# A change to a kernel

A Trainium2 kernel in Tile. Each change is traced through the code before it is run; then its result is given, and at the end why.

## The inputs

From the reference program:

~~~python
D_MODEL = 1024
BATCH = 1
SEQ = 512
DEPTH = 2
CHUNK = 64
N_A_LAYERS = DEPTH // 2
N_B_LAYERS = DEPTH - N_A_LAYERS
HEAD_DIM = 64
N_MIX_HEADS = (3 * D_MODEL // 4) // HEAD_DIM
D_MIX = N_MIX_HEADS * HEAD_DIM
N_MEM_HEADS = 4
D_MEMQ = D_MODEL - D_MIX
N_MEM = 256
LORA_W = 64
LORA_A = 64
LORA_V = 32
LORA_G = 128
LN_X_EPS = 64e-5
RMS_EPS = 1e-6
LEFT_CHUNKS = 8
BAND = (LEFT_CHUNKS + 1) * CHUNK
PAD_LEN = LEFT_CHUNKS * CHUNK
REL_CLIP = 256
REL_TABLE = CHUNK + REL_CLIP
D_FF = 256 * ((8 * D_MODEL // 3 + 255) // 256)
CONV_W = 3
kernel_name = 'hybrid_rwkv7_chunkattn_yoco_mem'
~~~

The reference program's inputs, by name, type and shape:

~~~text
x: float32 [1, 512, 1024]
mem: float32 [1, 256, 1024]
mem_norm: float32 [1024]
ln1: float32 [2, 1024]
ln2: float32 [2, 1024]
w_out: float32 [2, 1024, 1024]
w_mem_kv: float32 [2, 1024, 512]
ffn_in: float32 [2, 1024, 5632]
ffn_conv: float32 [2, 3, 2816]
ffn_conv_b: float32 [2, 2816]
ffn_out: float32 [2, 2816, 1024]
a_w_in: float32 [1, 1024, 2560]
a_mu_rkv: float32 [1, 3, 768]
a_mu_x: float32 [1, 3, 1024]
a_w0: float32 [1, 768]
a_w1: float32 [1, 1024, 64]
a_w2: float32 [1, 64, 768]
a_a0: float32 [1, 768]
a_a1: float32 [1, 1024, 64]
a_a2: float32 [1, 64, 768]
a_g1: float32 [1, 1024, 128]
a_g2: float32 [1, 128, 768]
a_k_k: float32 [1, 768]
a_k_a: float32 [1, 768]
a_r_k: float32 [1, 12, 64]
a_lnx_w: float32 [1, 768]
a_lnx_b: float32 [1, 768]
a_mu_v: float32 [0, 1024]
a_v0: float32 [0, 768]
a_v1: float32 [0, 1024, 32]
a_v2: float32 [0, 32, 768]
ln_kv: float32 [1024]
w_kv: float32 [1024, 1536]
b_w_in: float32 [1, 1024, 1024]
b_rel: float32 [1, 12, 320]
ln_f: float32 [1024]
~~~

## The kernel

This version passes the check below. Parts that the changes do not touch are left out, as marked.

~~~python
import math
from contextlib import ExitStack
import numpy as np
import concourse.bass as bass
import concourse.tile as tile
from concourse import mybir
from concourse._compat import with_exitstack
F32 = mybir.dt.float32
F32R = mybir.dt.float32r
AF = mybir.ActivationFunctionType
ALU = mybir.AluOpType
AX = mybir.AxisListType
I32 = mybir.dt.int32
PSUM = bass.MemoryType.PSUM
P = 128
S = 512
KD = 8
NPAIR = 6
NFF = 22
NMEM = 256
NCH = 8
RMS_EPS = 1e-6
LN_X_EPS = 64e-5
_VEC = [
# ... lines 25 to 33 left out
VOFF = {}
# ... lines 35 to 38 left out
NVEC = _o
_CST = [("ident", 128), ("ones_d", 2), ("blk1", 128), ("blkc", 128), ("hs1", 2), ("hsm", 2),
        ("m1", 128), ("i64", 64), ("x0", 128)]
COFF = {}
# ... lines 43 to 46 left out
NCST = _o
# ... lines 48 to 50 left out
    def put(name, a):
        o, n = COFF[name]
        c[:, o:o + n] = a
    i = np.arange(P)
    same = (i[:, None] // 64) == (i[None, :] // 64)
# ... lines 56 to 94 left out
def trunk_kernel(ctx, tc, A, out):
    nc = tc.nc
    PE, V, SC, GP = nc.tensor, nc.vector, nc.scalar, nc.gpsimd
    cp = ctx.enter_context(tc.tile_pool(name="cp", bufs=1))
    wp = ctx.enter_context(tc.tile_pool(name="wp", bufs=3))
    dp = ctx.enter_context(tc.tile_pool(name="dp", bufs=1, space=bass.MemoryType.DRAM))
    banks = {}
    def open_banks(stack, **n):
        for k, b in n.items():
            banks[k] = stack.enter_context(tc.tile_pool(name="ps" + k, bufs=b, space=PSUM))
    open_banks(ctx, D=2)
    cst = cp.tile([P, NCST], F32, name="cst")
    vec = cp.tile([P, NVEC], F32, name="vec")
    r1h = cp.tile([P, KD, S], F32R, name="r1h", tag="r1h")
    r1l = cp.tile([P, KD, S], F32R, name="r1l", tag="r1l")
    acc = cp.tile([P, S], F32, name="acc")
    rho = cp.tile([P, S], F32, name="rho")
    rc = cp.tile([P, 4], F32, name="rc")
    def C(name, lo=0, n=None):
        o, w = COFF[name]
        return cst[:, o + lo:o + lo + (w if n is None else n)]
    def Vc(name, i):
        return vec[:, VOFF[name][0] + i:VOFF[name][0] + i + 1]
    def ps_d(shape=(P, S)):
        return banks["D"].tile(list(shape), F32, name="psd", tag="psd")
    def ps_s(shape=(P, S)):
        return banks["S"].tile(list(shape), F32, name="pss", tag="pss")
    def ps_l(shape=(P, S)):
        return banks["L"].tile(list(shape), F32, name="psl", tag="psl")
    def ps_f():
        return banks["F"].tile([P, S], F32, name="psf", tag="psf")
    def ups():
        return ps_s((P, 8, 64))
    def open_tmp(stack, n):
        banks["tmp"] = stack.enter_context(tc.tile_pool(name="ep", bufs=n))
    def tmp(dt=F32, shape=(P, S)):
        return banks["tmp"].tile(list(shape), dt, name="tmp", tag="tmp")
    lo_on = [0]
    def split_w(raw, n, src=None):
        hi = wp.tile([P, 1024], F32R, name="whi", tag="whi")
        lo = wp.tile([P, 1024], F32R, name="wlo", tag="wlo")
        SC.copy(hi[:, :n], raw)
        if src is not None:
            SC.activation(lo[:, :n], raw, AF.Copy, scale=-1.0)
            GP.dma_start(lo[:, :n], src, accum_op=ALU.add)
        else:
            V.tensor_tensor(lo[:, :n], raw, hi[:, :n], op=ALU.subtract)
        return hi, lo
    def load_w(src, n=1024, lo=None):
        raw = wp.tile([P, 1024], F32, name="wraw", tag="wraw", bufs=2)
        nc.sync.dma_start(raw[:, :n], src)
        return split_w(raw[:, :n], n, src if (lo_on[0] if lo is None else lo) else None)
    def mm3(ps, wh, wl, ah, al, start, stop):
        PE.matmul(ps, wh, ah, start=start, stop=False)
        PE.matmul(ps, wh, al, start=False, stop=False)
        PE.matmul(ps, wl, ah, start=False, stop=stop)
    K8 = list(range(8))
    dense_at = [None]
    def behind_dense():
        return tc.issue_after(dense_at[0].ins)
    def dense(ps, units, act, order=None, start=True, stop=True):
# ... lines 156 to 168 left out
    def run(g):
        for y in g:
            assert not callable(y) or y()
    def pair_of(h_, l_):
        return lambda k: (h_[:, k], l_[:, k])
    def split_to(h_, l_, src):
        SC.copy(h_, src)
        V.tensor_tensor(l_, src, h_, op=ALU.subtract)
    def rsqrt_small(pool, a, n):
        r = pool.tile([P, 8], F32, name="rsq", tag="rsq")
        q = pool.tile([P, 8], F32, name="rsq2", tag="rsq2")
        V.tensor_scalar(r[:, :n].bitcast(I32), a.bitcast(I32), -0.5, 1597463007.0, op0=ALU.mult, op1=ALU.add)
        for _ in range(3):
            V.tensor_tensor(q[:, :n], r[:, :n], r[:, :n], op=ALU.mult)
            V.scalar_tensor_tensor(q[:, :n], q[:, :n], -0.5, a, op0=ALU.mult, op1=ALU.mult)
            V.scalar_tensor_tensor(r[:, :n], q[:, :n], 1.5, r[:, :n], op0=ALU.add, op1=ALU.mult)
        return r
    def norm_tile(src, m, gain, h_, l_):
        sq = acc if m == 0 else tmp()
        SC.activation(sq[:], src, AF.Square)
        if m:
            V.tensor_tensor(acc[:], acc[:], sq[:], op=ALU.add)
        if gain is not None:
            scaled_split(src, m, gain, h_, l_)
    def scaled_split(src, m, gain, h_, l_):
        return (SC.activation(h_[:, m], src, AF.Copy, scale=Vc(gain, m)),
                V.scalar_tensor_tensor(l_[:, m], src, Vc(gain, m), h_[:, m], op0=ALU.mult, op1=ALU.subtract))
    norm_at = [None]
    def norm_steps(acc_, rho_, n=4, rc_=None, tied=False):
        if tied:
            yield 0, 3000
        ps = ps_s()
# ... lines 201 to 203 left out
        a = cp.tile([P, 8], F32, name="rha", tag="rha")
# ... lines 205 to 216 left out
    def norm_rho(*args):
        run(norm_steps(*args))
    def mem_attention(l, score, cost, dst, pr_tile, pt_tile):
        prs, pts = {}, {}
        def rows(f, hh):
            st = cp.tile([P, 16], F32, name="mst", tag="mst", bufs=2)
# ... lines 223 to 239 left out
        def turn(f, hh):
            for kt in range(2):
                ps = ps_s()
                for qt in range(4):
                    o = (qt % 2) * 256 + kt * P
                    PE.transpose(ps[:, qt * P:(qt + 1) * P], prs[f, hh, qt // 2][:, o:o + P], C("ident"))
                yield 430
                t_ = pts[f, hh, kt] = pt_tile(f, hh, kt)
                SC.copy(t_, ps[:])
        def values(f):
            pso = ps_s()
            for kt in range(2):
                for hh in range(2):
                    hs = slice(hh * 64, hh * 64 + 64)
                    PE.matmul(pso[hs, :], vm[l][:, kt, (f * 2 + hh) * 64:(f * 2 + hh + 1) * 64], pts[f, hh, kt],
                              start=kt == 0, stop=kt == 1)
            yield 1720
            dst(f, pso)
# ... lines 258 to 267 left out
    def mem_cost(score):
        return 2 * (2 * (2 * score + 2 * 430) + 1720)
    def out_ahead(l, act, order, n, pre):
        for m in range(n):
            w = load_w(A["w_out"][l, m])
            ps = ps_d()
            pre.append((w, ps))
            yield from dense(ps[:], [(w, K8)], act, order=order, stop=False)
    def out_proj(l, act, gain, h_, l_, xT, order, pre=(), done=()):
        for m in range(KD):
            if m < len(pre):
                w, ps = pre[m]
                run(dense(ps[:], [(w, K8)], act, order=[k for k in order if k not in done], start=False))
            else:
                w = load_w(A["w_out"][l, m])
                ps = ps_f() if m in (2, 3) else ps_d()
                run(dense(ps[:], [(w, K8)], act, order=order))
            V.tensor_tensor(xT[:, m], xT[:, m], ps[:], op=ALU.add)
            norm_tile(xT[:, m], m, gain, h_, l_)
    PLAIN_RAW, BY_SEVEN = 6, (6, 7, 8, 10, 11, 12, 14, 15, 16, 18, 19)
    T1, T3, T2, T4 = range(4)
    def normed(k4, l, hp, xT, Nh, Nl, Mh, Ml):
# ... lines 290 to 295 left out
        su = hp.tile([P, 7, S], F32, name="raw", tag="raw", bufs=2)[:].rearrange("p a s -> p (a s)")[:, 0:1024]
        s_ = [su[:, i * 256:(i + 1) * 256] for i in range(4)]
        V.tensor_tensor(s_[T1], q(1), q(0), op=ALU.subtract)
        V.tensor_tensor(s_[T3], q(1), q(3), op=ALU.subtract)
        V.tensor_tensor(s_[T2], q(3), s_[T1], op=ALU.subtract)
        V.tensor_tensor(s_[T4], q(2), s_[T2], op=ALU.subtract)
        split_to(*(t[:, 2 * k4:2 * k4 + 2].rearrange("p a s -> p (a s)") for t in (Mh, Ml)), su)
    def ffn(l, hp, U, M, N, new_u, xT, after, last=None):
        (Uh, Ul), (Mh, Ml), (Nh, Nl) = U, M, N
        sp = hp.tile([P, 7, S], F32, name="sp", tag="sp")
        hid32 = {j: sp[:, j] for j in range(6)}
        def conv(g, j):
            c = tmp()
            SC.activation(c[:], g, AF.Identity, scale=Vc(f"cw2_{l}", j), bias=Vc(f"cb_{l}", j))
            conv_rest(c, g, j)
            return c
        def conv_rest(c, g, j):
            V.scalar_tensor_tensor(c[:, 1:S], g[:, 0:S - 1], Vc(f"cw1_{l}", j), c[:, 1:S], op0=ALU.mult, op1=ALU.add)
            V.scalar_tensor_tensor(c[:, 2:S], g[:, 0:S - 2], Vc(f"cw0_{l}", j), c[:, 2:S], op0=ALU.mult, op1=ALU.add)
            SC.activation(c[:], c[:], AF.Gelu)
# ... lines 316 to 332 left out
        XN = lambda k0, h: [tuple(t[:, k0 + k, h * 256:h * 256 + 256] for t in (Nh, Nl)) for k in range(4)]
        XT = lambda i: [tuple(t[:, 2 * k + i // 2, i % 2 * 256:i % 2 * 256 + 256] for t in (Mh, Ml)) for k in range(4)]
        def prod(ps, w, x):
            (wh, wl), o = w
            for k in range(4):
                for n in range(2):
                    PE.matmul(ps, wh[:, o + k * P:o + k * P + P], x[k][n], start=k == n == 0, stop=False)
            for k in range(4):
                PE.matmul(ps, wl[:, o + k * P:o + k * P + P], x[k][0], start=False, stop=k == 3)
        def seven(j):
            raw = hp.tile([P, 7, S], F32, name="raw", tag="raw", bufs=2)
# ... lines 344 to 374 left out
        hid = {}
        def halves(j, h, lo):
            hid[j] = h, lo
            split_to(h, lo, hid32[j])
# ... lines 379 to 385 left out
        for j in range(PLAIN_RAW, NFF):
# ... lines 387 to 390 left out
            if j == NFF - 2:
                hl = [hp.tile([P, 7, S], F32R, name="hl", tag="raw", bufs=2) for _ in range(2)]
# ... lines 393 to 397 left out
        sl = hp.tile([P, 7, S], F32R, name="sl", tag="sp")
# ... lines 399 to 412 left out
    HS = (top, bot)
# ... lines 414 to 416 left out
    lp = actx.enter_context(tc.tile_pool(name="lp", bufs=1))
    kmT0 = lp.tile([P, 2, NMEM], F32, name="kmT0")
    vm0 = lp.tile([P, 2, 256], F32, name="vm0")
    vm = {0: vm0}
    kv1 = dp.tile([2, P, 2, 256], F32, name="kv1", tag="kv1")
    gsh = lp.tile([P, S], F32R, name="gsh")
    gsl = lp.tile([P, S], F32R, name="gsl")
    zw = lp.tile([P, S], F32R, name="zw")
    E = lp.tile([P, NCH, 65], F32, name="E")
    Tt3 = lp.tile([P, 3, NCH, 64], F32, name="Tt3")
    Tts = [Tt3[:, n_] for n_ in range(3)]
    om = lp.tile([P, 18], F32, name="om")
    blk1 = lp.tile([P, P], F32R, name="blk1")
    zs = lp.tile([P, S], F32R, name="zs")
    kneg = lp.tile([P, 6], F32, name="kneg")
    oka, kah = (lp.tile([P, 6], F32, name=n_) for n_ in ("oka", "kah"))
    aw0h = lp.tile([P, 12], F32, name="aw0h")
    Xs = [lp.tile([P, 8, 16], F32, name="Xs" + "ab"[n_]) for n_ in range(2)]
    kp = actx.enter_context(tc.tile_pool(name="kp", bufs=1))
    def kt_(name, shape=(P, S), bufs=None, dt=F32):
        if bufs is None:
            return kp.tile(list(shape), dt, name=name, tag=name)
        return kp.tile(list(shape), dt, name=name, tag=name, bufs=bufs)
    def flat(t, n):
        return t[:].rearrange("p a b c -> p (a b c)").rearrange("p (m s) -> p m s", m=n)
    def bc8(ap):
        return ap.unsqueeze(1).to_broadcast([P, 8, 64])
    def lora_load(idx):
        raw = wp.tile([P, 1024], F32, name="wraw", tag="wraw", bufs=2)
        nc.sync.dma_start(raw[:], A["lora"][idx])
        return raw
# ... lines 448 to 451 left out
    lraw = wp.tile([P, 1024], F32, name="wraw", tag="wraw", bufs=2)
# ... lines 453 to 458 left out
    kraw = wp.tile([P, 1024], F32, name="wraw", tag="wraw", bufs=2)
# ... lines 460 to 464 left out
    for _ in range(6):
# ... lines 466 to 472 left out
    mrc = lp.tile([P, 4], F32, name="mrc")
    def lora_split(idx, raw, parts=1):
        hi, lo = zip(*((wp.tile([P, 1024], F32R, name="whi", tag="whi"), wp.tile([P, 1024], F32R, name="wlo", tag="wlo"))
# ... lines 476 to 480 left out
        for k in range(0, 8, n):
            s = slice(k * P, (k + n) * P)
            SC.copy(hi[0][:, s], raw[:, s])
            yield
            for nm, f0, f1 in ([("mux_w", 0, 64), ("mux_a", 64, 128)] if idx == 0 else [("mux_g", 0, 128)]):
                o = VOFF[nm][0] + k
                V.tensor_tensor(m3[:, k:k + n, f0:f1], r3[:, k:k + n, f0:f1],
                                vec[:, o:o + n].unsqueeze(2).to_broadcast([P, n, f1 - f0]), op=ALU.mult)
            SC.copy(hi[1][:, s], mraw[:, s])
            yield
        V.tensor_tensor(lo[0][:], raw[:], hi[0][:], op=ALU.subtract)
        V.tensor_tensor(lo[1][:], mraw, hi[1][:], op=ALU.subtract)
        yield list(zip(hi, lo))
    ls = lora_split(0, lraw, 2)
    for m in range(KD):
# ... lines 496 to 523 left out
        two = dense(pa[:], [(w, K8)], hact), dense(pb[:], [(wm, K8)], hact)
# ... lines 525 to 542 left out
    def mem_kv():
        for l in range(2):
# ... lines 545 to 551 left out
            for u in range(2):
                wh, wl = load_w(A["w_memv"][l, u])
                for j in range(4):
                    k = u * 4 + j
                    for t in range(2):
                        ws = slice(j * 256, (j + 1) * 256)
                        ts = slice(t * P, (t + 1) * P)
                        pt = ps[t][:, :256]
                        PE.matmul(pt, mh[:, k, ts], wh[:, ws], start=k == 0, stop=False)
# ... lines 561 to 568 left out
    MEMKV_COST = 2 * (16 * 648 + 8 * 650) + 600
    def c3(ap):
        return ap.rearrange("p (c t) -> p c t", c=NCH)
    I64 = COFF["i64"][0]
    def head_rsqrt(sq, sel, fix, bank, tied=False):
        ps = bank()
# ... lines 575 to 581 left out
        bc = tmp()
        V.tensor_copy(bc[:].rearrange("p (g c) -> p g c", c=64), r[:].unsqueeze(2).to_broadcast([P, 8, 64]))
        pt = bank()
        for t in range(4):
            PE.transpose(pt[:, t * P:(t + 1) * P], bc[:, t * P:(t + 1) * P], C("ident"))
        yield pt
    U = [(c, h, HS[h], HS[1 - h]) for c in range(NCH) for h in range(2)]
    MC = 16 * 80
    d2s = [dp.tile([2, 8, 2, 4, NCH, 32], F32, name="d2" + "ab"[n_], tag="d2" + "ab"[n_]) for n_ in range(2)]
    def prepare(i, T):
        weight = lambda j: load_w(A["wA"][i * 3 + j], lo=i > 1 or (i == 1 and j == 2))
        if i:
            T["w"] = weight(1)
        wa = kt_("wa", (P, 2, P))
        for h in range(2):
            nc.sync.dma_start(wa[HS[h]], A["wa2"][i].rearrange("p (a f) -> p a f", a=2))
        wah = kt_("wah", (P, 2, P), dt=F32R)
        wal = kt_("wal", (P, 2, P), dt=F32R)
        split_to(wah[:], wal[:], wa[:])
        pz = ps_s()
        pa = ps_s()
        PE.matmul(pz[:], wah[:, 0], zw[:], start=True, stop=False)
        PE.matmul(pa[:], wah[:, 1], zs[:], start=True, stop=False)
# ... lines 605 to 612 left out
        def proj(j, nm, nxt):
            w = T.pop("w")
            if nxt is not None:
                T["w"] = weight(nxt)
            ps = ps_d()
            yield from dense(ps[:], [(w, K8)], hact)
            p_ = tmp()
            V.tensor_tensor(p_[:], ps[:], rho[:], op=ALU.mult)
            d = kt_("v", bufs=2) if nm == "v" else kt_("krv", bufs=2)
            SC.activation(d[:], p_[:], AF.Copy, scale=om[:, j * 6 + i:j * 6 + i + 1])
            V.scalar_tensor_tensor(d[:, 1:S], p_[:, 0:S - 1], Vc("mu_" + nm, i), d[:, 1:S], op0=ALU.mult, op1=ALU.add)
            T[nm] = d
        dE = kt_("dE", (P, NCH), bufs=3)
        Ei = kt_("Ei")
        KB = kt_("KB", (P, NCH, 3, 64), bufs=2)
        AR = kt_("AR", (P, NCH, 2, 64), bufs=2)
        Tt = Tts[i % 3]
        bon = kt_("bon", bufs=3)
        kn = kt_("kn")
        kh = kt_("kh")
        def decay():
            cum = tmp()
            V.tensor_tensor_scan(cum[:], acc[:], sig[:], 0.0, op0=ALU.mult, op1=ALU.add)
            SC.activation(E[:, :, 1:65], c3(cum[:]), AF.Exp, scale=-math.exp(-0.5))
            SC.copy(dE[:], E[:, :, 64])
            SC.activation(Ei[:], cum[:], AF.Exp, scale=math.exp(-0.5))
            yield 0
        def keys():
# ... lines 641 to 643 left out
            SC.activation(sq[:], kn[:], AF.Square)
            hr = head_rsqrt(sq, "hs1", lambda o, p: V.tensor_scalar(o, p, 1e-24, None, op0=ALU.max), ps_s, i < NPAIR - 1)
            yield next(hr)
            pr_ = next(hr)
            V.tensor_tensor(kn[:], kn[:], pr_[:], op=ALU.mult)
            V.tensor_tensor(AR[:, :, 0, :], c3(kn[:]), E[:, :, 0:64], op=ALU.mult)
            b = tmp()
            V.scalar_tensor_tensor(b[:], th[:], 1.0, kn[:], op0=ALU.add, op1=ALU.mult)
            V.scalar_tensor_tensor(KB[:, :, 1, :], c3(b[:]), -0.5, c3(Ei[:]), op0=ALU.mult, op1=ALU.mult)
            f = tmp()
            SC.activation(f[:], th[:], AF.Identity, scale=kah[:, i:i + 1], bias=oka[:, i:i + 1])
            V.tensor_tensor(kh[:], k[:], f[:], op=ALU.mult)
            T["keys"] = V.tensor_tensor(KB[:, :, 0, :], c3(kh[:]), c3(Ei[:]), op=ALU.mult)
            yield 430
            psl = ups()
            for c, h, ap, vp in U:
                pe = PE.matmul(psl[ap, c], AR[ap, c, 0], KB[ap, c, 1], start=True, stop=True)
            Lc = kt_("Lc", (P, NCH, 32), bufs=2)
            d1 = dp.tile([2, 4, NCH, 16, 16], F32, name="d1", tag="d1", bufs=2)
            for u in range(4):
                rw = slice(u * 32, u * 32 + 32)
                SC.copy(Lc[rw], psl[rw, :, u % 2 * 32:u % 2 * 32 + 32])
                for b_ in range(2):
                    o = u * 32 + b_ * 16
                    nc.sync.dma_start(d1[b_, u].rearrange("c i s -> i c s"), Lc[o:o + 16, :, b_ * 16:b_ * 16 + 16])
            T["scores"] = pe, SC.copy(KB[:, :, 2, :], KB[:, :, 0, :])
            Lr = kt_("Lr", (P, 16, 16))
            for g in range(2):
# ... lines 672 to 675 left out
            for q in range(15):
                k, n = q // 2 + 1, 15 - q
                L1 = Lr[:, q + 1:, q:q + 1]
                if q == 0:
                    u = kt_("Xu", (P, 120))
                    uv = u[:].rearrange("p (m i) -> p m i", i=15)
                    V.tensor_tensor(uv, L1.rearrange("p i o -> p o i").to_broadcast([P, 8, 15]),
                                    X0[:, :, 0:1].to_broadcast([P, 8, 15]), op=ALU.mult)
                    V.tensor_tensor(X[:, :, 1:], X0[:, :, 1:], uv, op=ALU.add)
                    continue
# ... lines 686 to 691 left out
                uv = u[:, 0:k * n].rearrange("p (m i) -> p m i", i=n)
                V.tensor_tensor(uv, L1.rearrange("p i o -> p o i").to_broadcast([P, k, n]),
                                X[:, 0:k, q:q + 1].to_broadcast([P, k, n]), op=ALU.mult)
                V.tensor_tensor(X[:, 0:k, q + 1:], X[:, 0:k, q + 1:], uv, op=ALU.add)
            d2 = d2s[i % 2]
# ... lines 697 to 704 left out
            T.update(Lc=Lc, Tc=Tc)
            yield MC
        def bonus():
            r = T["r"]
            V.tensor_tensor(AR[:, :, 1, :], c3(r[:]), E[:, :, 1:65], op=ALU.mult)
            rk = tmp()
            V.scalar_tensor_tensor(rk[:], r[:], Vc("r_k", i), kh[:], op0=ALU.mult, op1=ALU.mult)
            rkh, rkl = tmp(F32R), tmp(F32R)
            split_to(rkh[:], rkl[:], rk[:])
            yield 0
            pb = ps_s()
            PE.matmul(pb[:], blk1[:], rkh[:], start=True, stop=False)
            PE.matmul(pb[:], blk1[:], rkl[:], start=False, stop=True)
# ... lines 718 to 721 left out
        at = {1: decay(), n0: kk, n0 + 3: kk, n0 + 6: kk, n0 + 8: bo}
# ... lines 723 to 730 left out
        V.tensor_tensor(bon[:], T["pb"][:], T["v"][:], op=ALU.mult)
        T.update(KB=KB, AR=AR, dE=dE, bon=bon, Tt=Tt)
    PREP_COST = 24 * 648 + 860 + 700 + 430 + MC + 430
    def front(i, T, nxt=None):
        v, KB, AR, Tt, Lc, Tc = c3(T["v"][:]), T["KB"], T["AR"], T["Tt"], T["Lc"], T["Tc"]
        ML = kt_("ML", (P, 2, NCH, 192), bufs=2)
        for c4 in range(2):
            ps = [ps_s((P, 4, 128)) for _ in range(2)]
            for c in range(4):
                cc = c4 * 4 + c
                for h in range(2):
                    PE.matmul(ps[h][:, c], KB[HS[h], cc, 1 - h:3 - h].rearrange("p s t -> p (s t)"),
                              AR[HS[h], cc].rearrange("p s t -> p (s t)"), start=True, stop=True)
            for h in range(2):
                V.tensor_tensor(ML[:, h, c4 * 4:c4 * 4 + 4, 0:128], ps[h][:],
                                C("m1").unsqueeze(1).to_broadcast([P, 4, 128]), op=ALU.mult)
            yield 1000
        Rq = kt_("Rq", (P, 8, 64), bufs=2)
        SC.copy(Rq[:], AR[:, :, 1, :])
        VT = kt_("VT", (P, 3, NCH, 64), bufs=2)
        def rows_kb():
            ps = [ups(), ups()]
            for c in range(8):
                for h in range(2):
                    PE.transpose(ps[h][:, c], KB[HS[h], c, 1 - h:3 - h].rearrange("p s t -> p (s t)"),
                                 cst[HS[h], I64:I64 + 64])
            for h in range(2):
                SC.copy(ML[:, h, :, 128:192], ps[h][:])
        def rows_av():
            ps = [ups(), ups()]
            for c in range(8):
                for h in range(2):
                    PE.matmul(ps[h][HS[h], c], AR[HS[h], c, 0], cst[HS[h], I64:I64 + 64], start=True, stop=True)
                for h in range(2):
                    PE.matmul(ps[h][HS[1 - h], c], v[HS[h], c], C("blkc", h * 64, 64)[HS[h]], start=True, stop=True)
            for h in range(2):
                SC.copy(VT[:, h], ps[h][:])
        rows_av()
        yield 1000
        rows_kb()
# ... lines 771 to 775 left out
        def tied():
            order = ExitStack()
            for ins in (dense_at[0],) if nxt is None else (nxt["keys"], *nxt["scores"]):
                order.enter_context(tc.issue_after(ins.ins))
            return order
# ... lines 781 to 783 left out
        if nxt is None:
            tc.keep_in_program_order(tn)
        ps = ps_s((P, 8, 16))
        for c2 in range(0, 8, 2):
            with tied():
                for c in (c2, c2 + 1):
                    for u in range(4):
                        rw = slice(u * 32, u * 32 + 32)
                        PE.matmul(ps[rw, c], Lc[rw, c], Tc[rw, c, 16:32], start=True, stop=True,
                                  tile_position=(u * 32, u * 32))
            if c2 < 6:
                yield 200
        Y = kt_("Y", (P, NCH, 16))
        with tied():
            SC.copy(Y[:], ps[:])
            for u in range(4):
                rw = slice(u * 32, u * 32 + 32)
                tt = SC.copy(Tt[rw, :, u % 2 * 32:u % 2 * 32 + 32], Tc[rw])
                if nxt is None and u == 0:
                    tc.keep_in_program_order(tt)
        yield 200, 600
        ps = ps_s((P, 8, 16))
        for c in range(8):
            for u in range(4):
                rw = slice(u * 32, u * 32 + 16)
                PE.matmul(ps[rw, c], Tn[rw, c, 0:16], Y[rw, c], start=True, stop=True, tile_position=(u * 32, u * 32))
            if c in (1, 3, 5):
                yield 200
        for u in range(4):
            rw = slice(u * 32, u * 32 + 16)
            SC.copy(Tt[rw, :, u % 2 * 32 + 16:u % 2 * 32 + 32], ps[rw])
        yield 200
        T.update(Rq=Rq, ML=ML, VT=VT)
    FRONT_COST = 2 * 1000 + 1000 + 3 * 800
    def own_tiles():
        return (kt_("W", (P, 8, 64)), kt_("MQ", (P, 8, 128)), kt_("X", (P, 8, 32)), kt_("Tl", (P, NCH, 32)),
                kt_("g2h", (P, P), dt=F32R), kt_("g2l", (P, P), dt=F32R), ps_l)
    def other_tiles():
        ar = kt_("AR", (P, NCH, 2, 64), bufs=2)[:].rearrange("p c s t -> p (c s t)")
        part = lambda o, n: ar[:, o:o + 8 * n].rearrange("p (c t) -> p c t", c=8)
        mq = kt_("KB", (P, NCH, 3, 64), bufs=2)[:].rearrange("p c s t -> p (c s t)")[:, 0:1024]
        mq = mq.rearrange("p (c t) -> p c t", c=8)
        g = kt_("Lr", (P, 2, P), dt=F32R)
        return part(0, 64), mq, part(512, 32), part(768, 32), g[:, 0], g[:, 1], ps_d
    def back(i, T, dst, tiles=own_tiles, go=None):
        Rq, dE, bon, ML, VT, Tt = (T[n] for n in ("Rq", "dE", "bon", "ML", "VT", "Tt"))
        W, MQ, X5, Tl, g2h, g2l, bank = tiles()
        for lo in (slice(0, 32), slice(64, 96)):
            V.transpose(Tl[lo], Tt[lo, :, 0:32])
        ps = ups()
        for c, h, ap, vp in U:
            lo, hi_ = slice(h * 64, h * 64 + 32), slice(h * 64 + 32, h * 64 + 64)
            PE.matmul(ps[hi_, c, 0:32], ML[lo, h, c, 32:64], Tl[lo, c], start=True, stop=True,
                      tile_position=(h * 64, h * 64 + 32))
        for h in range(2):
            hi_ = slice(h * 64 + 32, h * 64 + 64)
            SC.copy(X5[hi_], ps[hi_, :, 0:32])
        yield 650
        ps = ups()
        for c, h, ap, vp in U:
            PE.matmul(ps[ap, c], ML[vp, h, c, 0:64], VT[vp, h, c], start=True, stop=True)
        SC.copy(VT[:, 2], ps[:])
        yield MC
        ps = ups()
        for c, h, ap, vp in U:
            lo, hi_ = slice(h * 64, h * 64 + 32), slice(h * 64 + 32, h * 64 + 64)
            PE.matmul(ps[lo, c, 0:32], X5[hi_, c], Tt[hi_, c, 32:64], start=True, stop=True,
                      tile_position=(h * 64 + 32, h * 64))
        for h in range(2):
            lo = slice(h * 64, h * 64 + 32)
            SC.copy(Tt[lo, :, 32:64], ps[lo, :, 0:32])
        yield 650, 400
        for c4 in (slice(0, 4), slice(4, 8)):
            ps = ps_s((P, 4, 2, 64))
            for c in range(c4.start, c4.stop):
                for h in range(2):
                    PE.matmul(ps[HS[h], c % 4], Tt[HS[h], c], VT[HS[h], h:3:2 - h, c], start=True, stop=True)
            SC.copy(W[:, c4], ps[:, :, 0])
            for h in range(2):
                SC.copy(VT[HS[h], h, c4], ps[HS[h], :, 1])
            yield 1100
        G, St = VT[:, 2], W
        yield 0, 300
        for c4 in (slice(0, 4), slice(4, 8)):
            ps = ps_s((P, 4, 128))
            for c in range(c4.start, c4.stop):
                for h in range(2):
                    PE.matmul(ps[HS[h], c % 4], W[HS[h], c], ML[HS[h], h, c, 64:192], start=True, stop=True)
            V.tensor_tensor(MQ[:, c4, 64:128], ps[:, :, 64:128], C("i64").unsqueeze(1).to_broadcast([P, 4, 64]), op=ALU.add)
            V.tensor_tensor(MQ[:, c4, 0:64], ps[:, :, 0:64], Rq[:, c4], op=ALU.add)
            yield 1100
        g2 = tmp(F32, (P, P))
        nc.sync.dma_start(g2, A["g2"][i])
        psg = ups()
        for c, h, ap, vp in U:
            PE.matmul(psg[ap, c], ML[:, h, c, 128:192], VT[:, h, c], start=True, stop=True)
        V.tensor_tensor(G, psg[:], dE[:].unsqueeze(2).to_broadcast([P, NCH, 64]), op=ALU.mult)
        SC.copy(St[:, 1], G[:, 0])
        yield MC
        psc = bank((P, 8, 64))
        psy = bank((P, 8, 64))
        for c in range(8):
            for h in range(2):
                PE.matmul(psy[HS[h], c], VT[:, h, c], ML[:, h, c, 64:128], start=c == 0, stop=False)
        yield 1700
        for c in range(8):
            if 0 < c < 7:
                for h in range(2):
                    PE.matmul(psc[HS[h], c], MQ[HS[h], c, 64:128], St[HS[h], c], start=True, stop=True)
                V.scalar_tensor_tensor(St[:, c + 1], psc[:, c], dE[:, c:c + 1], G[:, c], op0=ALU.mult, op1=ALU.add)
                yield 150
            if c:
                for h in range(2):
                    PE.matmul(psy[HS[h], c], St[HS[h], c], MQ[HS[h], c, 0:64], start=False, stop=c == 7)
                yield 150, (600 if c < 7 else 0)
        yc = tmp()
        SC.copy(yc[:], psy[:].rearrange("p c t -> p (c t)"))
        T["state"] = True
        sq = tmp()
# ... lines 903 to 905 left out
        yield 0, 1700
        hr = head_rsqrt(sq, "hsm", lambda o, p: V.tensor_scalar(o, p, LN_X_EPS, None, op0=ALU.add), ps_s)
        yield next(hr)
        pr_ = next(hr)
# ... lines 910 to 915 left out
        V.tensor_tensor(yc[:], yc[:], bon[:], op=ALU.add)
        dst(i, yc, pg)
        yield 1080
    BACK_COST = 2 * 650 + 2 * MC + 4 * 1100 + 1700 + 6 * 150 + 7 * 150 + 700 + 1080
    mixd = dp.tile([4, P, S], F32, name="mixd", tag="mixd")
    def dst_mix(i, yc, pg):
        V.tensor_tensor(yc[:], yc[:], pg[:], op=ALU.mult)
        if i < 4:
            nc.sync.dma_start(mixd[i], yc[:])
        else:
            split_to(r1h[:, i], r1l[:, i], yc[:])
    def q_mem(src, act, qm):
        for f in range(2):
            w = load_w(src(f))
            ps = ps_d()
            yield from dense(ps[:], [(w, K8)], act)
            V.scalar_tensor_tensor(qm[f], ps[:], 0.125, rho[:], op0=ALU.mult, op1=ALU.mult)
    def dst_mem(f, pso):
        SC.copy(r1h[:, 6 + f], pso[:])
        V.tensor_tensor(r1l[:, 6 + f], pso[:], r1h[:, 6 + f], op=ALU.subtract)
    def flush_mix():
        for m in range(4):
            t_ = tmp()
            with tc.issue_after(Ts[NPAIR - 1]["sent"].ins):
                nc.sync.dma_start(t_[:], mixd[m])
            split_to(r1h[:, m], r1l[:, m], t_[:])
            yield 1
    def chain(*gs_):
        for g in gs_:
            yield from g
    def lora_one():
        with tc.issue_after(norm_at[0].ins):
            *_, lw_ = lora_split(1, lora_load(1))
        yield from lora_pair(1, *lw_)
    lora0 = lora_pair(0, *lw)
    for _ in range(20):
# ... lines 952 to 959 left out
    for _ in range(5):
        next(first)
    memT = [flat(kt_("AR", (P, NCH, 2, 64), bufs=2), 4) for _ in range(2)]
    for u in range(2):
        nc.sync.dma_start(memT[u], A["memT"][:, 4 * u:4 * u + 4])
# ... lines 965 to 982 left out
    for st_ in range(NPAIR - 1):
        gens = [(front(st_, Ts[st_], Ts[st_ + 1]), 1.069 * FRONT_COST), (prepare(st_ + 1, Ts[st_ + 1]), .971 * PREP_COST)]
        if st_ > 0:
            gens.insert(0, (back(st_ - 1, Ts[st_ - 1], dst_mix), 1.003 * BACK_COST))
        weave(gens, tc)
    qmA = [kt_("kn")[:], kt_("kh")[:]]
    spare = flat(kt_("KB", (P, NCH, 3, 64), bufs=2), 3)
    ptA = [spare[:, 0], spare[:, 1], spare[:, 2], E[:].rearrange("p c t -> p (c t)")[:, :S]]
    prA = [kt_("a"), kt_("Ei")]
    def score_a(ps, f, hh, qc):
        PE.matmul(ps, qmA[f][HS[hh], qc], kmT0[HS[hh], f], start=True, stop=True)
    mA = mem_attention(0, score_a, 860, dst_mem, lambda hh, q2: prA[q2] if hh else kt_("krv", bufs=2),
                       lambda f, hh, kt: ptA[hh * 2 + kt])
    over = set()
    def later(ns):
        yield 0, ns
    def told(g, n):
        yield from g
        over.add(n)
    def ahead():
        yield lambda: "mem" in over and "state" in Ts[NPAIR - 1]
        yield from out_ahead(0, act1, AHEAD, 2, pre)
    AHEAD = [0, 1, 2, 3, 4, 6, 7]
    a_, b_ = NPAIR - 2, NPAIR - 1
    weave([(told(back(a_, Ts[a_], dst_mix), "back"), 1.5 * BACK_COST),
           (chain(front(b_, Ts[b_]), later(6000), back(b_, Ts[b_], dst_mix, other_tiles, lambda: "back" in over)),
            1.5 * (FRONT_COST + BACK_COST)),
           (told(chain(q_mem(lambda f: A["wA"][18 + f], hact, qmA), flush_mix(), mA), "mem"),
            16 * 648 + mem_cost(860)),
# ... lines 1012 to 1014 left out
    mid = ctx.enter_context(tc.tile_pool(name="mid", bufs=1))
    xT = mid.tile([P, KD, S], F32, name="xT")
    r2h = mid.tile([P, KD, S], F32R, name="r2h")
    r2l = mid.tile([P, KD, S], F32R, name="r2l")
# ... lines 1019 to 1024 left out
    hp = fctx.enter_context(tc.tile_pool(name="hpA", bufs=1))
    def new_h(i, dt):
        return hp.tile([P, KD, S], dt, name="u" + "hl"[i], tag="u" + "hl"[i])
# ... lines 1028 to 1034 left out
    with ExitStack() as bctx:
        open_banks(bctx, S=6)
        open_tmp(bctx, 4)
        bp = bctx.enter_context(tc.tile_pool(name="bp", bufs=1))
        ap_ = bctx.enter_context(tc.tile_pool(name="ap", bufs=2))
        mixb = dp.tile([KD, P, S], F32, name="mixb", tag="mixb")
        kmT1, vm1 = (bp.tile([P, 2, 256], F32, name=n_) for n_ in ("kmT1", "vm1"))
# ... lines 1042 to 1044 left out
        def put_aside(m, src):
            t_ = tmp()
            SC.copy(t_[:], src)
            nc.sync.dma_start(mixb[m], t_[:])
        def take_back(*ms):
            for m in ms:
                yield lambda: (m if m < 4 else f"m{m - 6}") in done
                t_ = tmp()
                nc.sync.dma_start(t_[:], mixb[m])
                split_to(r2h[:, m], r2l[:, m], t_[:])
                yield 1
# ... lines 1056 to 1058 left out
        LAG = 3
        UNITS = [0, 1, "m0", "m1", 2, 3, 4, 5]
        def after_unit(i, n):
            at = UNITS.index(i) - n
            return lambda: at < 0 or UNITS[at] in done
        def q_proj(i, T, unit=None):
            yield after_unit(i if unit is None else unit, 3)
            w = load_w(A["wB"][i])
            ps = ps_d()
            yield from dense(ps[:], [(w, K8)], act2)
            q = tmp()
            V.scalar_tensor_tensor(q[:], ps[:], 0.125, rho[:], op0=ALU.mult, op1=ALU.mult)
            qs = ap_.tile([P, 2, S], F32R, name="qs", tag="qs", bufs=3)
            for h in range(2):
                SC.copy(qs[HS[h], h], q[HS[h]])
                V.tensor_tensor(qs[HS[1 - h], h], q[HS[h]], qs[HS[h], h], op=ALU.subtract)
            T["q"] = qs
        def k_proj(i, T):
# ... lines 1077 to 1082 left out
            ks = ap_.tile([P, 2, S], F32R, name="ks", tag="ks")
            kl = ap_.tile([P, 2, S], F32R, name="kl", tag="kl")
# ... lines 1085 to 1091 left out
        def v_proj(g):
            yield lambda: g < 2 or 2 * g - 3 in done
            vS[g] = ap_.tile([P, 4, 256], F32, name="vS", tag="vS")
# ... lines 1095 to 1108 left out
        def attention(i, T):
            yield lambda: "k" in T and i // 2 in vS
            qs, (ks, kl) = T["q"], T["k"]
            big = [ap_.tile([P, S], F32, name="big", tag="big", bufs=3) for hh in range(2)]
# ... lines 1113 to 1115 left out
            pts = [ap_.tile([P, 4, S], F32, name="ptT", tag="ptT", bufs=3) for hh in range(2)]
            sbs = {}
            def rows(hh, qt):
                n = (qt + 1) * P
                st = ap_.tile([P, 4], F32, name="st", tag="st", bufs=6)
# ... lines 1121 to 1125 left out
                sb = sbs[hh, qt] = ap_.tile([P, S], F32, name="sb", tag="sb", bufs=4)
# ... lines 1127 to 1131 left out
            def turn(hh, qt):
                n = (qt + 1) * P
                pst_ = ps_s()
                for kt in range(qt + 1):
                    PE.transpose(pst_[:, kt * P:(kt + 1) * P], sbs[hh, qt][:, kt * P:(kt + 1) * P], C("ident"))
                yield n * 0.85
                SC.copy(pts[hh][:, 0:qt + 1, qt * P:(qt + 1) * P], pst_[:, :n].rearrange("p (a b) -> p a b", b=P))
# ... lines 1139 to 1157 left out
        ATT_COST = 2 * 1280 * 1.7 + 2300
# ... lines 1159 to 1162 left out
        def pt_tile(f, hh, kt):
            if f not in ptB:
                ptB[f] = ap_.tile([P, 4, S], F32, name="ptT", tag="ptT", bufs=3)
            return ptB[f][:, hh * 2 + kt]
        Tm = [{}, {}]
        def mem_qk(f):
            yield from q_proj(6 + f, Tm[f], f"m{f}")
            yield after_unit(f"m{f}", 2)
            ks = ap_.tile([P, 2, S], F32R, name="ks", tag="ks")
            kl = ap_.tile([P, 2, S], F32R, name="kl", tag="kl")
            for h in range(2):
                SC.copy(ks[HS[h], h, :NMEM], kmT1[HS[h], f])
                SC.copy(ks[HS[1 - h], h, :NMEM], kmT1[HS[h], f])
                for rows_ in HS:
                    V.tensor_tensor(kl[rows_, h, :NMEM], kmT1[HS[h], f], ks[HS[h], h, :NMEM], op=ALU.subtract)
            Tm[f]["k"] = ks, kl
        def score_b(ps, f, hh, qc):
            ks, kl = Tm[f]["k"]
            PE.matmul(ps, Tm[f]["q"][:, hh, qc], ks[:, hh, :NMEM], start=True, stop=False)
            PE.matmul(ps, Tm[f]["q"][:, hh, qc], kl[:, hh, :NMEM], start=False, stop=True)
        def dst_memb(f, pso):
            put_aside(6 + f, pso[:])
            done.add(f"m{f}")
        def wait_for(c):
            yield c
        memB = mem_attention(1, score_b, 430, dst_memb,
                             lambda hh, q2: ap_.tile([P, S], F32, name="sb", tag="sb", bufs=4), pt_tile)
# ... lines 1190 to 1197 left out
    with ExitStack() as fctx:
        open_banks(fctx, S=2, F=4)
        open_tmp(fctx, 6)
        hp = fctx.enter_context(tc.tile_pool(name="hpB", bufs=1))
        out_proj(1, act2, "ln2_1", r1h, r1l, xT, [0, 1, 2, 6, 7, 3, 4, 5], pre, [0, 1, 2, 6, 7, 3])
        norm_rho(acc, rho[:])
        def after(m):
            norm_tile(xT[:, m], m, None, None, None)
            SC.activation(xT[:, m], xT[:, m], AF.Copy, scale=Vc("ln_f", m))
        def finish(us, hid):
            m = KD - 1
            hts = (slice(0, 256), slice(256, 512))
            def half(u):
                ps = pss[u] = ps_d((P, 256))
                yield from dense(ps[:], us, lambda k: tuple(t[:, hts[u]] for t in hid(k)))
            def store(u):
# ... lines 1214 to 1223 left out
                for g in range(0, KD, 4):
                    o = wp.tile([P, 1024], F32, name="wraw", tag="wraw", bufs=2)
# ... lines 1226 to 1233 left out
        def new_r1(i, dt):
            return cp.tile([P, KD, S], dt, name=("r1h", "r1l")[i], tag=("r1h", "r1l")[i])
        nh_, nl_ = (hp.tile([P, KD, S], F32R, name=n_, tag=n_) for n_ in ("nh", "nl"))
        ffn(1, hp, (r1h, r1l), (r2h, r2l), (nh_, nl_), new_r1, xT, after, finish)
def _wtile(w, nf=P):
    nk = w.shape[0] // P
    nm = w.shape[1] // nf
    return np.ascontiguousarray(w.reshape(nk, P, nm, nf).transpose(2, 1, 0, 3).reshape(nm, P, nk * nf))
def _vtile(w):
    n = w.shape[1] // 256
    return np.ascontiguousarray(w.reshape(2, 4, P, n, 256).transpose(3, 0, 2, 1, 4).reshape(n, 2, P, 1024))
def _cols(v):
    return v.reshape(-1, P).T
def layout(i):
    g = {k: np.asarray(v) for k, v in i.items()}
    A = {}
# ... lines 1250 to 1267 left out
    lo = np.concatenate([g["a_w1"][0], g["a_a1"][0], g["a_g1"][0]], axis=1)
# ... lines 1269 to 1287 left out
def kernel(**inputs):
# ... lines 1289 to 1292 left out
    A = layout(inputs)
    nc = _bacc.Bacc("TRN2", target_bir_lowering=False, num_devices=1)
    arrays, aps = {}, {}
    for name, a in A.items():
        arrays[f"in_{name}_dram"] = a
        aps[name] = nc.dram_tensor(f"in_{name}_dram", a.shape, _mybir.dt.from_np(a.dtype), kind="ExternalInput").ap()
    out = nc.dram_tensor("out_0_dram", (P, KD, S), F32, kind="ExternalOutput").ap()
# ... lines 1300 to 1305 left out
~~~

## The check

Each version is built for the chip and then run in the instruction-level simulator with its race detector on. The run must end, and the outputs must be finite and agree with the reference within bounds. A version can fail by a data race, a semaphore race, a deadlock, NaN or inf, wrong values, a read of memory that it has not written, or a refusal by the build. The simulator fills memory that was never written with NaN and refuses most reads of bytes that still belong to an earlier tile. Tile gives a tile its slot at its first write; tiles of one tag take their slots in the order in which the code first writes them, while other ready work may be reordered; a deadlock over slots is found when the kernel is built. The race detector takes semaphore waits and drains, with what follows from them, as order. Queue order serves between TensorE's matmuls and transposes, except in the row-tile case below; on another engine it does not order a compute instruction's write after an earlier compute instruction's read, whatever the distance. It also counts as data races, when nothing orders them, two engines on one PSUM bank and 32-partition quadrant, reads included; two matmuls from different row tiles of one tiling mode into one bank and quadrant; and two Pool instructions in which different Q7 cores both read or both write the same 16 partitions, the cores being counted from each operand's start partition. A wait on an engine's compute instruction covers its earlier compute instructions. Most reads of SBUF or PSUM bytes last written under another tensor's name are refused, padding included.

## Change 1, to the kernel above

~~~diff
--- before.py
+++ after.py
@@ -587,6 +587,17 @@
         yield pt
     U = [(c, h, HS[h], HS[1 - h]) for c in range(NCH) for h in range(2)]
     MC = 16 * 80
+    EVEN, ODD = [0, 2, 4, 6], [1, 3, 5, 7]
+    def slot(c, h):
+        return h ^ (c & 1)
+    def four():
+        for c2 in range(4):
+            for par in range(2):
+                for h in range(2):
+                    c = c2 * 2 + par
+                    yield c, c2, par, h, slot(c, h)
+    def par_of(t, par):
+        return t.rearrange("p (a e) t -> p a e t", e=2)[:, :, par]
     d2s = [dp.tile([2, 8, 2, 4, NCH, 32], F32, name="d2" + "ab"[n_], tag="d2" + "ab"[n_]) for n_ in range(2)]
     def prepare(i, T):
         weight = lambda j: load_w(A["wA"][i * 3 + j], lo=i > 1 or (i == 1 and j == 2))
@@ -739,10 +750,11 @@
             for c in range(4):
                 cc = c4 * 4 + c
                 for h in range(2):
-                    PE.matmul(ps[h][:, c], KB[HS[h], cc, 1 - h:3 - h].rearrange("p s t -> p (s t)"),
+                    u = slot(cc, h)
+                    PE.matmul(ps[u][:, c], KB[HS[h], cc, 1 - u:3 - u].rearrange("p s t -> p (s t)"),
                               AR[HS[h], cc].rearrange("p s t -> p (s t)"), start=True, stop=True)
-            for h in range(2):
-                V.tensor_tensor(ML[:, h, c4 * 4:c4 * 4 + 4, 0:128], ps[h][:],
+            for u in range(2):
+                V.tensor_tensor(ML[:, u, c4 * 4:c4 * 4 + 4, 0:128], ps[u][:],
                                 C("m1").unsqueeze(1).to_broadcast([P, 4, 128]), op=ALU.mult)
             yield 1000
         Rq = kt_("Rq", (P, 8, 64), bufs=2)
@@ -752,17 +764,19 @@
             ps = [ups(), ups()]
             for c in range(8):
                 for h in range(2):
-                    PE.transpose(ps[h][:, c], KB[HS[h], c, 1 - h:3 - h].rearrange("p s t -> p (s t)"),
+                    u = slot(c, h)
+                    PE.transpose(ps[u][:, c], KB[HS[h], c, 1 - u:3 - u].rearrange("p s t -> p (s t)"),
                                  cst[HS[h], I64:I64 + 64])
-            for h in range(2):
-                SC.copy(ML[:, h, :, 128:192], ps[h][:])
+            for u in range(2):
+                SC.copy(ML[:, u, :, 128:192], ps[u][:])
         def rows_av():
             ps = [ups(), ups()]
-            for c in range(8):
+            for c in EVEN + ODD:
                 for h in range(2):
                     PE.matmul(ps[h][HS[h], c], AR[HS[h], c, 0], cst[HS[h], I64:I64 + 64], start=True, stop=True)
                 for h in range(2):
-                    PE.matmul(ps[h][HS[1 - h], c], v[HS[h], c], C("blkc", h * 64, 64)[HS[h]], start=True, stop=True)
+                    u = slot(c, h)
+                    PE.matmul(ps[u][HS[1 - u], c], v[HS[h], c], C("blkc", h * 64, 64)[HS[h]], start=True, stop=True)
             for h in range(2):
                 SC.copy(VT[:, h], ps[h][:])
         rows_av()
@@ -828,22 +842,26 @@
     def back(i, T, dst, tiles=own_tiles, go=None):
         Rq, dE, bon, ML, VT, Tt = (T[n] for n in ("Rq", "dE", "bon", "ML", "VT", "Tt"))
         W, MQ, X5, Tl, g2h, g2l, bank = tiles()
-        for lo in (slice(0, 32), slice(64, 96)):
-            V.transpose(Tl[lo], Tt[lo, :, 0:32])
-        ps = ups()
-        for c, h, ap, vp in U:
-            lo, hi_ = slice(h * 64, h * 64 + 32), slice(h * 64 + 32, h * 64 + 64)
-            PE.matmul(ps[hi_, c, 0:32], ML[lo, h, c, 32:64], Tl[lo, c], start=True, stop=True,
-                      tile_position=(h * 64, h * 64 + 32))
-        for h in range(2):
-            hi_ = slice(h * 64 + 32, h * 64 + 64)
-            SC.copy(X5[hi_], ps[hi_, :, 0:32])
+        for par in range(2):
+            for h in range(2):
+                u = h ^ par
+                V.transpose(par_of(Tl[u * 64:u * 64 + 32], par), par_of(Tt[h * 64:h * 64 + 32, :, 0:32], par))
+        ps = [ps_s((P, 4, 128)) for _ in range(2)]
+        for c, c2, par, h, u in four():
+            lo, hi_ = slice(u * 64, u * 64 + 32), slice(h * 64 + 32, h * 64 + 64)
+            PE.matmul(ps[par][hi_, c2, 0:32], ML[lo, u, c, 32:64], Tl[lo, c], start=True, stop=True,
+                      tile_position=(u * 64, h * 64 + 32))
+        for par in range(2):
+            for h in range(2):
+                hi_ = slice(h * 64 + 32, h * 64 + 64)
+                SC.copy(par_of(X5[hi_], par), ps[par][hi_, :, 0:32])
         yield 650
-        ps = ups()
-        for c, h, ap, vp in U:
-            PE.matmul(ps[ap, c], ML[vp, h, c, 0:64], VT[vp, h, c], start=True, stop=True)
-        SC.copy(VT[:, 2], ps[:])
-        yield MC
+        ps = [ps_s((P, 4, 128)) for _ in range(2)]
+        for c, c2, par, h, u in four():
+            PE.matmul(ps[par][HS[h], c2, 0:64], ML[HS[1 - u], u, c, 0:64], VT[HS[1 - u], u, c], start=True, stop=True)
+        for par in range(2):
+            SC.copy(par_of(VT[:, 2], par), ps[par][:, :, 0:64])
+        yield MC / 2
         ps = ups()
         for c, h, ap, vp in U:
             lo, hi_ = slice(h * 64, h * 64 + 32), slice(h * 64 + 32, h * 64 + 64)
@@ -853,30 +871,30 @@
             lo = slice(h * 64, h * 64 + 32)
             SC.copy(Tt[lo, :, 32:64], ps[lo, :, 0:32])
         yield 650, 400
-        for c4 in (slice(0, 4), slice(4, 8)):
-            ps = ps_s((P, 4, 2, 64))
-            for c in range(c4.start, c4.stop):
-                for h in range(2):
-                    PE.matmul(ps[HS[h], c % 4], Tt[HS[h], c], VT[HS[h], h:3:2 - h, c], start=True, stop=True)
-            SC.copy(W[:, c4], ps[:, :, 0])
-            for h in range(2):
-                SC.copy(VT[HS[h], h, c4], ps[HS[h], :, 1])
-            yield 1100
+        ps = [ps_s((P, 4, 2, 64)) for _ in range(2)]
+        for c, c2, par, h, u in four():
+            PE.matmul(ps[par][HS[u], c2], Tt[HS[h], c], VT[HS[h], h:3:2 - h, c], start=True, stop=True)
+        for par in range(2):
+            SC.copy(par_of(W, par), ps[par][:, :, 0])
+            for u in range(2):
+                SC.copy(par_of(VT[HS[u], u], par), ps[par][HS[u], :, 1])
+        yield 1100
         G, St = VT[:, 2], W
-        yield 0, 300
-        for c4 in (slice(0, 4), slice(4, 8)):
-            ps = ps_s((P, 4, 128))
-            for c in range(c4.start, c4.stop):
-                for h in range(2):
-                    PE.matmul(ps[HS[h], c % 4], W[HS[h], c], ML[HS[h], h, c, 64:192], start=True, stop=True)
-            V.tensor_tensor(MQ[:, c4, 64:128], ps[:, :, 64:128], C("i64").unsqueeze(1).to_broadcast([P, 4, 64]), op=ALU.add)
-            V.tensor_tensor(MQ[:, c4, 0:64], ps[:, :, 0:64], Rq[:, c4], op=ALU.add)
-            yield 1100
+        yield 0, 900
+        ps = [ps_s((P, 4, 128)) for _ in range(2)]
+        for c, c2, par, h, u in four():
+            PE.matmul(ps[par][HS[h], c2], W[HS[u], c], ML[HS[u], u, c, 64:192], start=True, stop=True)
+        for par in range(2):
+            V.tensor_tensor(par_of(MQ[:, :, 64:128], par), ps[par][:, :, 64:128],
+                            C("i64").unsqueeze(1).to_broadcast([P, 4, 64]), op=ALU.add)
+            V.tensor_tensor(par_of(MQ[:, :, 0:64], par), ps[par][:, :, 0:64], par_of(Rq, par), op=ALU.add)
+        yield 1100
         g2 = tmp(F32, (P, P))
         nc.sync.dma_start(g2, A["g2"][i])
         psg = ups()
         for c, h, ap, vp in U:
-            PE.matmul(psg[ap, c], ML[:, h, c, 128:192], VT[:, h, c], start=True, stop=True)
+            u = slot(c, h)
+            PE.matmul(psg[ap, c], ML[:, u, c, 128:192], VT[:, u, c], start=True, stop=True)
         V.tensor_tensor(G, psg[:], dE[:].unsqueeze(2).to_broadcast([P, NCH, 64]), op=ALU.mult)
         SC.copy(St[:, 1], G[:, 0])
         yield MC
@@ -884,7 +902,8 @@
         psy = bank((P, 8, 64))
         for c in range(8):
             for h in range(2):
-                PE.matmul(psy[HS[h], c], VT[:, h, c], ML[:, h, c, 64:128], start=c == 0, stop=False)
+                u = slot(c, h)
+                PE.matmul(psy[HS[h], c], VT[:, u, c], ML[:, u, c, 64:128], start=c == 0, stop=False)
         yield 1700
         for c in range(8):
             if 0 < c < 7:
@@ -916,7 +935,7 @@
         V.tensor_tensor(yc[:], yc[:], bon[:], op=ALU.add)
         dst(i, yc, pg)
         yield 1080
-    BACK_COST = 2 * 650 + 2 * MC + 4 * 1100 + 1700 + 6 * 150 + 7 * 150 + 700 + 1080
+    BACK_COST = 2 * 650 + 1.5 * MC + 2 * 1100 + 1700 + 6 * 150 + 7 * 150 + 700 + 1080
     mixd = dp.tile([4, P, S], F32, name="mixd", tag="mixd")
     def dst_mix(i, yc, pg):
         V.tensor_tensor(yc[:], yc[:], pg[:], op=ALU.mult)
~~~

### Trace

1. The hunks, in order.
- Hunk 1 adds `EVEN`, `ODD`, `slot(c, h) = h ^ (c & 1)`, `four()` and `par_of`, a view of the chunks of one parity.
- Hunk 2, scores in `front`: the `pss` tile, the `KB` window and the `ML` index go by `u`.
- Hunk 3: the same in `rows_kb`. `rows_av` runs `EVEN + ODD`, and its v matmul goes to `ps[u][HS[1 - u], c]`.
- Hunk 4, `back`: four transposes into `Tl`. Two matmul stages each take two `(P, 4, 128)` tiles in place of one `ups()`.
- Hunk 5: the `W`/`VT` and `MQ` stages hold two tiles at once, split by parity. `psg` reads by `u`.
- Hunk 6: `psy` reads by `u`.
- Hunk 7: `BACK_COST`, the weave weight of `back`.

2. The mapping. For even c, u = h. For odd c, u = 1 - h. `four()` yields (c, h, u) = (0,0,0), (0,1,1), (1,0,1), (1,1,0), and ends (7,0,1), (7,1,0). The loop in `back` has `lo, hi_ = slice(h * 64, ...)` beside `ap = HS[h]`, so `HS[0]` is taken as partitions 0-63 and `HS[1]` as 64-127. The definitions of `top` and `bot` are left out.

3. The rule that applies. The check counts two matmuls from different row tiles of one tiling mode into one bank and quadrant as a race, and queue order does not serve across row tiles. The Trainium skill, "TensorE: Matmul & The Clock Gate", states that the row position follows the start partition of `lhsT`/`rhs` and the column position follows the output's start partition. So each tile needs a list of which row tile writes which quadrant.

4. Scores. `ps = [ps_s((P, 4, 128)) for _ in range(2)]` gives 4·128·4 = 2048 bytes per partition, one bank each.
- `lhsT` is `KB[HS[h], cc, 1 - u:3 - u]` flattened: K = 64 on partitions `HS[h]`, M = 128. The output `ps[u][:, c]` therefore covers all four quadrants.
- Before the change `ps[h]` was the target, so `ps[0]` was fed only from row 0 and `ps[1]` only from row 64.
- After it, for c4 = 0: cc=0,h=0 has row 0 into `ps[0][:, 0]`; cc=0,h=1 has row 64 into `ps[1][:, 0]`; cc=1,h=0 has row 0 into `ps[1][:, 1]`; cc=1,h=1 has row 64 into `ps[0][:, 1]`.
- cc=2 repeats cc=0. The last trip, cc=7, repeats cc=1.
- Each bank now receives matmuls of one shape (K 64, M 128, N 128) from row 0 and from row 64, on the same quadrants.

5. Does anything order those pairs? The second and third matmuls are adjacent on the PE queue, both write `ps[1]`, and they come from rows 64 and 0.
- They write disjoint columns, 0-127 and 128-255, so neither consumes the other's result.
- The readers `V.tensor_tensor(ML[:, u, ...], ps[u][:], ...)` come after all eight matmuls, and the `yield 1000` comes later still.
- The operands `KB` and `AR` were written by other engines before these matmuls, so waits on them do not cover the earlier matmul of the pair.
- Two TensorE writes into one tile get only queue order from Tile. In these lines, with outputs on all four quadrants, separation of row tiles depends on giving each its own PSUM tile, which `ps[h]` did and `ps[u]` undoes.
- The Trainium skill, "PSUM — Partial Sum Buffer", states that different row tiles cannot access one bank together, that software must synchronise them, and that such writes raised the collision error in measurement.
- This is a bank conflict in the first score group of the first `front` call.

6. `rows_kb`. `ps[u][:, c]` is `[128, 64]`, written by a transpose of `KB[HS[h], ...]` against `cst[HS[h], I64:I64 + 64]`. Here c=0,h=1 (row 64) and c=1,h=0 (row 0) both write `ps[1]` on all quadrants, back to back. This is the same conflict, later in `front`.

7. `rows_av`. The first matmul sends row h into `ps[h][HS[h], c]`. For even c the second sends row h into `ps[h][HS[1 - h], c]`.
- For odd c,h=0 the target is `ps[1][HS[0], c]` from row 0, while even c,h=1 wrote `ps[1][HS[0], c]` from row 64.
- The `EVEN + ODD` order puts c=6,h=1 and c=1,h=0 three instructions apart, with no semaphore wait among these lines. Distance gives no order across row tiles, so this is a third conflict.
- Coverage: for each c both halves of both tiles are written, so `SC.copy(VT[:, h], ps[h][:])` reads written bytes only.

8. `Tl` transposes. For par=1,h=0 the source is `Tt[0:32]` at odd chunks and the destination is `Tl[64:96]`.
- Both views have shape `[32, 4, 32]`, and both start on a quadrant boundary.
- The four transposes fill `Tl[0:32]` and `Tl[64:96]` for all eight chunks, which is what `Tl[lo, c]` reads.
- The Trainium skill does not say whether a DVE transpose may change start partition. A build refusal remains a small possibility.

9. Parity tiles in `back`. Within `ps[par]` the parity is fixed.
- First stage: output quadrant `h * 64 + 32` always comes from row `(h ^ par) * 64`.
- Second stage: `HS[h]` comes from `HS[1 - u]`.
- `W` stage: `HS[u]` comes from `HS[h]`.
- `MQ` stage: `HS[h]` comes from `HS[u]`.
- Each quadrant of each tile has one row tile, so no conflict arises here.
- The copies read `ps[par][hi_, :, 0:32]` and `ps[par][:, :, 0:64]`, exactly the written ranges.

10. Values for c=1, h=0, u=1.
- `ML[:, 1, 1]` uses window `0:2`, so the K rows are on 0-63 and the B rows on 64-127.
- v of head 0 lands in `VT[HS[0], 1, 1]`, and the second stage reads `ML[HS[0], 1, 1, 0:64]` with `VT[HS[0], 1, 1]`: K rows with v.
- `ML[64:96, 1, 1, 32:64]` is the B block, matching `Tl[64:96]`.
- `VT[HS[0], 0:3:2, 1]` reads slot 0 (a of head 0) and slot 2. All matmuls precede the copies into `VT[HS[u], u]`.
- The copy puts head 0's result in `VT[HS[1], 1, 1]` and `W[HS[1], 1]`, where `psg`, `psy` and the `MQ` matmul look for it.
- This relies on `m1` acting alike on both halves; its lines in `_constants` are left out. The indexing itself is consistent.

11. Slots. Three `back` stages now hold two `pss` tiles at once. Each pair is written and read before the stage's `yield`. The buffer count of bank S in this phase and the body of `weave` are left out, so a slot deadlock cannot be counted out; `front` already takes two at once at `ps = [ups(), ups()]`. No SBUF tile grows.

12. Weighing. The conflict of steps 4 and 5 is certain on every schedule and is met first at run time. Those of steps 6 and 7 follow in the same function. A build refusal at the shifted transpose or a slot deadlock would come earlier, but neither is shown by the printed lines. The forecast is a PSUM bank race between row tiles 0 and 64 in the score matmuls of `front`.

Verdict before the run: it fails with a data race (chance of passing: 6 in 100).

### Result

The version failed with a data race.

~~~text
PsumBankConflict: PSUM bank conflict (core 0): PE WRITE(pss_976) and the earlier PE WRITE(pss_976) both use PSUM bank 4, partitions 0-31, and nothing orders them: the earlier instruction is PE instruction #410 and engine PE is only synchronized with PE instructions through #359. PSUM collision: two Tensor Engine matmuls from different row tiles (stationary operands at SBUF partitions 64 and 0, tiling mode 64x128) write the same PSUM bank quadrant (partitions 0-127 and 0-127) without ordering. The PE array runs different row tiles of one tiling mode concurrently; on trn2 this is NRT error 1004 (PSUM_COLLISION) at 4 or more fp32 columns per matmul and silently wrong sums at 1-2 columns.
Prior Instruction I-978 :  PE Matmult out=[dt.float32@pss_976_set:[[512, 128], [1, 128]]] in=[dt.float32@AR_325_set+65536:[[1024, 64], [1, 128]], dt.float32@KB_324_set+98304:[[1536, 64], [1, 128]]] start_tensor_calc=True stop_tensor_calc=True tile_size=(64, 128) tile_position=(64, 0) 
Current Instruction I-979 :  PE Matmult out=[dt.float32@pss_976_set+128:[[512, 128], [1, 128]]] in=[dt.float32@AR_325_set+128:[[1024, 64], [1, 128]], dt.float32@KB_324_set+192:[[1536, 64], [1, 128]]] start_tensor_calc=True stop_tensor_calc=True tile_size=(64, 128) tile_position=(0, 0) 
~~~

## Trying a fix

Steps 4 and 5 found this fault: I-978 from row 64 and I-979 from row 0 both write `pss_976`. Steps 6 and 7 give the same slip. Here each quadrant of each PSUM tile is to have one row tile; copies must move parities into the `u` slots. `rows_av` needs odd chunks in a separate bank.

~~~diff
--- before.py
+++ after.py
@@ -752,9 +752,10 @@
                 for h in range(2):
                     u = slot(cc, h)
-                    PE.matmul(ps[u][:, c], KB[HS[h], cc, 1 - u:3 - u].rearrange("p s t -> p (s t)"),
+                    PE.matmul(ps[h][:, c], KB[HS[h], cc, 1 - u:3 - u].rearrange("p s t -> p (s t)"),
                               AR[HS[h], cc].rearrange("p s t -> p (s t)"), start=True, stop=True)
-            for u in range(2):
-                V.tensor_tensor(ML[:, u, c4 * 4:c4 * 4 + 4, 0:128], ps[u][:],
-                                C("m1").unsqueeze(1).to_broadcast([P, 4, 128]), op=ALU.mult)
+            for h in range(2):
+                for par in range(2):
+                    V.tensor_tensor(par_of(ML[:, h ^ par, c4 * 4:c4 * 4 + 4, 0:128], par), par_of(ps[h][:], par),
+                                    C("m1").unsqueeze(1).to_broadcast([P, 2, 128]), op=ALU.mult)
             yield 1000
         Rq = kt_("Rq", (P, 8, 64), bufs=2)
@@ -766,18 +767,26 @@
                 for h in range(2):
                     u = slot(c, h)
-                    PE.transpose(ps[u][:, c], KB[HS[h], c, 1 - u:3 - u].rearrange("p s t -> p (s t)"),
+                    PE.transpose(ps[h][:, c], KB[HS[h], c, 1 - u:3 - u].rearrange("p s t -> p (s t)"),
                                  cst[HS[h], I64:I64 + 64])
+            for h in range(2):
+                for par in range(2):
+                    SC.copy(par_of(ML[:, h ^ par, :, 128:192], par), par_of(ps[h][:], par))
+        def rows_av():
+            ps = [ps_s((P, 4, 64)) for _ in range(2)]
+            for c in EVEN:
+                for h in range(2):
+                    PE.matmul(ps[h][HS[h], c // 2], AR[HS[h], c, 0], cst[HS[h], I64:I64 + 64], start=True, stop=True)
+                for h in range(2):
+                    PE.matmul(ps[h][HS[1 - h], c // 2], v[HS[h], c], C("blkc", h * 64, 64)[HS[h]], start=True, stop=True)
+            for h in range(2):
+                SC.copy(par_of(VT[:, h], 0), ps[h][:])
+            ps = ps_s((P, 2, 4, 64))
+            for c in ODD:
+                for h in range(2):
+                    PE.matmul(ps[HS[h], h, c // 2], AR[HS[h], c, 0], cst[HS[h], I64:I64 + 64], start=True, stop=True)
+                for h in range(2):
+                    PE.matmul(ps[HS[h], slot(c, h), c // 2], v[HS[h], c], C("blkc", h * 64, 64)[HS[h]], start=True, stop=True)
             for u in range(2):
-                SC.copy(ML[:, u, :, 128:192], ps[u][:])
-        def rows_av():
-            ps = [ups(), ups()]
-            for c in EVEN + ODD:
-                for h in range(2):
-                    PE.matmul(ps[h][HS[h], c], AR[HS[h], c, 0], cst[HS[h], I64:I64 + 64], start=True, stop=True)
-                for h in range(2):
-                    u = slot(c, h)
-                    PE.matmul(ps[u][HS[1 - u], c], v[HS[h], c], C("blkc", h * 64, 64)[HS[h]], start=True, stop=True)
-            for h in range(2):
-                SC.copy(VT[:, h], ps[h][:])
+                SC.copy(par_of(VT[:, u], 1), ps[:, u])
         rows_av()
         yield 1000
~~~

Scores and `rows_kb` now send row h only to `ps[h]`. In `rows_av` the even tiles follow h, and in the odd tile `HS[h]` is written only by row h. Four parity copies fill `ML` and slots 0 and 1 of `VT` as `back` reads them. In the order written, `front` needs at most two `pss` tiles at once, but one more is taken per call, so slot order could still deadlock. A value or ordering fault in `back`, hidden so far, is the larger risk; a pass is likely. Chance of passing: 80 in 100.

The patched version passed the check.

The passed run confirms that no two row tiles meet unordered in the patched places, that the values agree and that the extra `pss` tile causes no deadlock; it was not run on a chip. The patch cures the fault and keeps the parity layout. It gives up fewer, larger evacuations: four instead of two per score group, in `rows_kb` and in `rows_av`, which also takes a third tile. No hunk was tested alone.

## Why change 1 failed

The rule is in the message and in the Trainium skill, "PSUM — Partial Sum Buffer": different row tiles must not write one bank and quadrant together, and software must synchronise them. The two agree. At 128 columns a chip would be exposed to error 1004, so the harm is real. Before the change, choosing the tile by `ps[h]`, like the operands by `HS[h]`, kept the row tiles apart.

The trace in hindsight. Steps 4 and 5 decided it. One count in step 11 is false: four `back` stages, not three, now hold two `pss` tiles at once, two in hunk 4 and two in hunk 5. The verdict does not rest on that count.

The conflicts of steps 6 and 7 were not reached in the failing run, and the patched version has neither, since it rewrites both places.

The message's operands at partitions 64 and 0 confirm the reading of `HS` in step 2. The failing version was built and ran, so the refusal feared in step 8 and the slot deadlock of step 11 did not occur; what the chip does with the shifted transpose is not run. Step 10 leaned on the left-out `m1`, but that is no new demand: slot `u` keeps the `KB` window that slot `h` had, so `m1` meets the same two layouts as in the kernel that passed. The failing version's values were never compared, but the patched version keeps the same `ML` and `VT` layout and its values agree, which bears step 10 out.

To carry over. When a change alters the index that picks the PSUM tile or the output partitions of matmuls with K below 128, list for each tile and quadrant the operands' start partitions. Two row tiles of one tiling mode meeting there need a semaphore wait or an explicit drain between them, separate tiles or separate quadrants, even on disjoint columns.
